# A change to a kernel

A Trainium2 kernel in raw Bass. Each change is traced through the code before it is run; then its result is given, and at the end why.

## The inputs

From the reference program:

~~~python
D_MODEL = 1024
BATCH = 1
SEQ = 256
DEPTH = 2
GRID_W = 64
CTX_LEN = 256
N_MIXERS = 3
MIX_CONV = 0
MIX_ATTN = 1
MIX_MLSTM = 2
NORM_EPS = 1e-6
FFN_HIDDEN = 2816
CONV_WIDTH = 3
ATTN_HEAD_DIM = 128
ATTN_Q_HEADS = D_MODEL // ATTN_HEAD_DIM
ATTN_KV_HEADS = 2
ATTN_GROUP = ATTN_Q_HEADS // ATTN_KV_HEADS
ATTN_Q_DIM = ATTN_Q_HEADS * ATTN_HEAD_DIM
ATTN_KV_DIM = ATTN_KV_HEADS * ATTN_HEAD_DIM
ATTN_QKV_DIM = ATTN_Q_DIM + 2 * ATTN_KV_DIM
Q_BLOCK = 128
ROPE_THETA = 10000.0
MLSTM_HEADS = 4
MLSTM_DV = D_MODEL // MLSTM_HEADS
MLSTM_DK = MLSTM_DV // 2
MLSTM_CHUNK = 64
MLSTM_KD = MLSTM_HEADS * MLSTM_DK
MLSTM_N_GATES = 4 * MLSTM_HEADS
MLSTM_KVG_DIM = MLSTM_KD + D_MODEL + MLSTM_N_GATES
MLSTM_IN_DIM = MLSTM_KVG_DIM + MLSTM_KD + D_MODEL
N_MEM = 256
D_MIX = D_MODEL
SB_HEADS = 8
SB_HEAD_DIM = (D_MIX // 2) // SB_HEADS
SB_WIDTH = SB_HEADS * SB_HEAD_DIM
SB_BLOCK = 128
RET_HEADS = 4
RET_HEAD_DIM = (D_MIX // 2) // RET_HEADS
RET_WIDTH = RET_HEADS * RET_HEAD_DIM
def setup_inputs(seed=0):
    out = dict(first_inputs(seed))
    for name, value in second_inputs(seed + 1).items():
        if name != "x":
            out[name + "_2"] = value
    return out
def setup_inputs(seed=0):
    import zlib
    import numpy as np
    out = dict(_drawn_inputs(seed))
    spreads = {}
    factors = {'attn_q_g': 6.551,
     'attn_k_g': 6.704,
     'mix_norm_2': 3.548,
     'sb_norm_2': 4.801,
     'ret_norm_2': 5.603,
     'xa_norm_2': 8.0,
     'mem_norm_2': 7.642,
     'peer_norm_2': 8.139,
     'final_norm_2': 32.161}
    for name, (base, spread) in spreads.items():
        noise = np.random.default_rng([zlib.crc32(name.encode()), seed]).standard_normal(out[name].shape)
        drawn = base * np.exp(spread * noise) if base else spread * noise
        out[name] = jnp.asarray(drawn.astype(out[name].dtype))
    for name, factor in factors.items():
        out[name] = (out[name] * factor).astype(out[name].dtype)
    return out
~~~

## The kernel

This version passes the check below. Parts that the changes do not touch are left out, as marked.

~~~python
from contextlib import ExitStack, contextmanager
import numpy as np
P = 128
D = 1024
KD = D // P
TOK = 256
F = 2816
KF = F // P
SLOTS = 4
MOD_UNITS = 144
MOD_TILE = [3, 0, 4, 5, 1, 6, 2, 7]
MOD_BY_PE, MOD_BY_DVE = (1, 4, 6), (0, 2, 3, 5, 7)
# ... lines 13 to 46 left out
LAYER_VECS = 40
# ... lines 48 to 64 left out
    def next(self, k=1):
        self.n += k
        return self.at(self.n)
# ... lines 68 to 84 left out
def two_blocks(nc, io):
# ... lines 86 to 90 left out
    with ctx:
# ... lines 92 to 105 left out
        layer_vecs = sb("layer_vecs", LAYER_VECS)
# ... lines 107 to 174 left out
        x2 = area.take("x2", KD * TOK, k=KD)
        h2 = area.take("h2", KD * TOK, k=KD)
        squares2 = h2
# ... lines 178 to 230 left out
        h2_hi = h2_area.take("h2_hi", KD * TOK, f32r, k=KD)
        h2_lo = h2_area.take("h2_lo", KD * TOK, f32r, k=KD)
# ... lines 233 to 260 left out
        after = P * len(MIX_CONSTS)
# ... lines 262 to 266 left out
        ps = [ps_pairs[n // 2][:, n % 2 * 512:(n % 2 + 1) * 512] for n in range(8)]
# ... lines 268 to 292 left out
        for name in [
# ... lines 294 to 305 left out
            "squared", "gathered", "summed", "rooted", "inverted", "scale_ready", "scaled", "normed",
            "key_scale", "tile_high", "tile_low",
# ... lines 308 to 326 left out
        S = sems
# ... lines 328 to 454 left out
        def _(pe):
# ... lines 456 to 492 left out
            def wait(name, k=1):
                pe.wait_ge(S[name], T[name].next(k))
# ... lines 495 to 780 left out
            for layer in range(LAYERS):
# ... lines 782 to 789 left out
                h, rows = pair(h2_hi, h2_lo), pair_rows(h2_hi, h2_lo)
# ... lines 791 to 913 left out
                for u in range(4):
                    for c in query_tiles(u):
                        if c == 15:
                            wait("tile_low", KD)
# ... lines 918 to 983 left out
                if layer == LAYERS - 1:
                    for s in range(2):
                        for k in range(KD):
                            pe.matmul(ps[4 + 2 * s + k // 4][:, k % 4 * P:(k % 4 + 1) * P], x2[:, k, s * P:(s + 1) * P], ident,
# ... lines 988 to 1008 left out
        def _(act):
            T = tallies()
            all_t = list(T.values())
            def wait(name, k=1):
                act.wait_ge(S[name], T[name].next(k))
            def refill():
# ... lines 1015 to 1020 left out
                act.activation(high[:, slot * UNIT:(slot + 1) * UNIT], raw[:, slot * UNIT:(slot + 1) * UNIT], ACT.Copy)\
# ... lines 1022 to 1034 left out
            def residual_squares(x, sq, cols, units, table=True, gained=None):
                if table:
                    act.preload_act_table_set("sqrt_and_others")
                for o in range(KD):
# ... lines 1039 to 1042 left out
                    if gained:
                        hi, gain_at = gained
                        act.activation(hi[:, o, :], x[:, o, :], ACT.Copy, scale=gain_at(o))                            .then_inc(S["normed"], 1)
# ... lines 1046 to 1051 left out
            def shift(layer, sub, streams):
                wait("vectors_ready")
                for k in range(KD):
                    for cols, stream in streams:
                        wait("scaled")
# ... lines 1057 to 1059 left out
            def high_of(hi, whole=h2):
                for k in range(KD):
                    wait("scaled")
                    act.activation(hi[:, k, :], whole[:, k, :], ACT.Copy).then_inc(S["normed"], 1)
# ... lines 1064 to 1086 left out
            def to_sbuf(outs, func=ACT.Copy, first=0):
# ... lines 1088 to 1091 left out
            def rows_to_sbuf(outs, units, bank=0):
                used(units)
                for s, out in enumerate(outs):
                    act.activation(out, ps[bank + s][:, 0:out.shape[-1]], ACT.Copy).then_inc(S["evacuated"], 1)
            def softmax_heads(items, scale, keys, out, n_out, ahead=None):
                def flip(n):
                    wait("flipped")
                    act.activation(probs_t[:, n % 2, 0:keys], ps[2 + n % 2][:, 0:keys], ACT.Copy)\
                        .then_inc(S["flip_copied"], 1)
                def result(n):
                    wait("pv_ready")
                    act.activation(out(*items[n]), ps[4 + n % 2][:, 0:n_out * P].rearrange("p (o t) -> p o t", o=n_out),
                                   ACT.Copy).then_inc(S["o_copied"], 1)
# ... lines 1105 to 1130 left out
            act.activation(sum_row, ps[7][0:1, :], ACT.Copy).then_inc(S["row_kept"], 1)
            for s in range(SLOTS):
                act.wait_ge(raw_full[s], 16)
                act.activation(high[:, s * UNIT:(s + 1) * UNIT], raw[:, s * UNIT:(s + 1) * UNIT], ACT.Copy)\
# ... lines 1135 to 1138 left out
            def layer_gain(first):
                return lambda k: layer_vecs[:, first + k:first + k + 1]
# ... lines 1141 to 1154 left out
            activate_tiles(KD, ACT.Copy, 512, 2 * HALF)
# ... lines 1156 to 1161 left out
            def heads_to_sbuf(parts, first):
                for u, (out, squared) in enumerate(parts):
                    bank = unpaired(ps[(first + u) % 4][:, 0:out.shape[-1]])
                    wait("unit_used")
                    act.activation(by_halves(out), bank, ACT.Copy)
# ... lines 1167 to 1180 left out
            for s in range(4):
                act.activation(av[:, s, :], ps[2 + s][:, 0:KVH * HD], ACT.Copy).then_inc(S["evacuated"], 1)
# ... lines 1183 to 1187 left out
            ffn(1, 2, LAT, one, (None, None), x2, squares0, (h2_hi, lambda k: vecs2[:, k:k + 1]))
            whole = slice(0, TOK)
            for layer in range(LAYERS):
# ... lines 1191 to 1201 left out
                used(4)
                T["evacuated"].next(20)
                for c in range(4):
                    used(1)
                    wait("evacuated")
                    act.activation(r_g[:, c, :], r_g[:, c, :], ACT.Silu).then_inc(S["gate_ready"], 1)
                act.preload_act_table_set("natural_log_exp_and_others")
                for hd in range(SBH):
                    wait("z_ready")
                    act.activation(z[:, hd * SPAN:(hd + 1) * SPAN], ps[hd % 4][:, 0:SPAN], ACT.Copy, scale=SBD ** -0.5)\
                        .then_inc(S["z_copied"], 1)
                for half in range(2):
                    wait("z_copied", 4)
                    part = slice(half * 4 * SPAN, (half + 1) * 4 * SPAN)
                    act.activation(soft[:, part], z[:, part], ACT.Abs).then_inc(S["act_step"], 1)
                    wait("act_step")
                    act.activation(soft[:, part], soft[:, part], ACT.Exp, scale=-1.0).then_inc(S["act_step"], 1)
                    wait("act_step")
                    act.activation(soft[:, part], soft[:, part], ACT.Ln, bias=1.0).then_inc(S["soft_ready"], 1)
                def memory_keys(c, bank):
                    wait("unit_used")
                    act.activation(by_halves(x_k[:, c, :]), unpaired(ps[bank][:, 0:TOK]), ACT.Copy).then_inc(S["evacuated"], 1)
                    refill()
                def memory_values(half, banks):
                    used(4)
                    for s, n in enumerate(banks):
                        act.activation(x_v[:, s, half * 512:(half + 1) * 512], ps[n][:, :], ACT.Copy)\
                            .then_inc(S["evacuated"], 1)
                for c in range(3):
                    memory_keys(c, 4 + c)
                for hd in range(SBH):
                    wait("stick_arg")
                    part = stick[:, hd * SPAN:(hd + 1) * SPAN]
                    act.activation(part, part, ACT.Relu, scale=-1.0).then_inc(S["act_step"], 1)
                    wait("act_step")
                    act.activation(part, part, ACT.Exp, scale=-1.0).then_inc(S["stick_exp"], 1)
                memory_keys(3, 7)
                memory_keys(4, 6)
                act.preload_act_table_set("sqrt_and_others")
                wait("broken_o")
                for c in range(2):
                    ins = act.activation(squares2[:, 2 * c:2 * c + 2, :], ps[4 + c][:, :].rearrange("p (c t) -> p c t", c=2),
                                         ACT.Square)
                ins.then_inc(S["squared"], 1)
                for c in range(2):
                    act.activation(heads_o[:, 2 * c:2 * c + 2, :], ps[4 + c][:, :].rearrange("p (c t) -> p c t", c=2),
                                   ACT.Copy)
                wait("ret_o")
                for c in range(2):
                    mm = act.activation(r_qk[:, 2 * c:2 * c + 2, :], ps[6 + c][:, :].rearrange("p (c t) -> p c t", c=2),
                                        ACT.Copy)
                mm.then_inc(S["mean_ready"], 1)
                wait("head_summed")
                act.activation(head_roots[:, 0:16], ps[0][:, 0:16], ACT.Sqrt, bias=eps, scale=1.0 / SBD)\
                    .then_inc(S["head_rooted"], 1)
                memory_keys(5, 4)
                wait("centred")
                act.activation(squares2[:, 0:4, :], r_qk[:, 0:4, :], ACT.Square).then_inc(S["squared"], 1)
                memory_keys(6, 5)
                wait("head_summed", 2)
                act.activation(head_roots[:, 16:24], ps[0][:, 16:24], ACT.Sqrt, bias=eps, scale=1.0 / HD)\
                    .then_inc(S["head_rooted"], 1)
                memory_keys(7, 6)
                memory_values(0, (4, 5))
                memory_values(1, (6, 0))
                T["evacuated"].next(12)
                residual_squares(x2, squares2, whole, 1, table=False, gained=(h2_hi, layer_gain(16)))
                to_sbuf([x_q[:, c, :] for c in range(5)])
                roots(whole)
                act.preload_act_table_set("exp_and_others")
                to_sbuf([x_q[:, c, :] for c in range(5, KD - 1)], first=5)
                T["evacuated"].next(8)
                def last_queries():
                    wait("unit_used")
                    act.activation(by_halves(x_q[:, KD - 1, :]), unpaired(ps[(KD - 1) % 4][:, 0:TOK]), ACT.Copy)\
                        .then_inc(S["evacuated"], 1)
                    refill()
                softmax_heads([(hd, qt) for hd in range(XH) for qt in range(2)], lambda n: query_scale[:, n % 2:n % 2 + 1], TOK,
                              lambda hd, qt: x_o_hi[:, 2 * hd:2 * hd + 2, qt * P:(qt + 1) * P], 2, last_queries)
                residual_squares(x2, squares2, whole, 1, gained=(mixed_hi, layer_gain(32)))
# ... lines 1282 to 1288 stand in the diff
                        act.activation(by_halves(p_q_hi[:, c, :]), unpaired(ps[c % 4][:, 0:TOK]), ACT.Copy)\
                            .then_inc(S["evacuated"], 1)
                        refill()
                        if u == 1:
                            for k in range(2 * (c - 5), 2 * (c - 5) + 2):
                                tile_high(k)
                    if u == 0:
                        roots(whole)
                        wait("key_scale")
                    wait("unit_used")
                    for s in range(2):
                        act.activation(scores[:, s, 4 * u:4 * u + 4, :],
                                       ps[key_bank(u) + s][:, :].rearrange("p (c k) -> p c k", c=4), ACT.Copy,
                                       scale=key_scale[:, s:s + 1])\
                            .then_inc(S["evacuated"], 1)
                    refill()
                T["evacuated"].next(24)
                def held(j, refilled=True):
                    wait("unit_used")
                    if refilled and j % 2 == 0:
                        wait(f"spilled{j // 2 % 2}", 16)
                    act.activation(by_halves(acts_out[:, j % 4, :]), unpaired(ps[j % 2][:, 0:TOK]), ACT.Gelu)\
                        .then_inc(S["gelu_done"], 1)
                    T["gelu_done"].next()
                    refill()
                def spill(j, pair):
                    act.wait_ge(S["gelu_done"], T["gelu_done"].value())
                    act.dma_start(acts_dram[pair], acts_out[:, j % 4 - 1:j % 4 + 1, :]).then_inc(S[f"spilled{j // 2 % 2}"], 16)
                wait("x2_stored", 16)
                for j in range(4):
                    held(j, False)
                    if j % 2:
                        spill(j, j // 2)
                with repeat(act, ROUTING // 4 - 3, all_t, {"unit_used": 4, "gelu_done": 4, "spilled0": 16, "spilled1": 16}) as i:
                    for j in range(4):
                        held(j)
                        if j % 2:
                            spill(j, i * 2 + (2 + j // 2))
                wait("best_ready")
                act.activation(choice[:, 2, :], choice[:, 2, :], ACT.Exp).then_inc(S["gate_exp"], 1)
                for j in range(ROUTING - 8, ROUTING):
                    held(j)
                    if j % 2:
                        spill(j, j // 2)
                for a, out in ((2, gates_of), (0, picked[:, 1, :]), (1, picked[:, 0, :])):
                    wait("choice_flipped")
                    act.activation(out, ps[4 + a][:, 0:TOK], ACT.Copy).then_inc(S["picked_ready"], 1)
                def keep_spread(g, first):
                    wait("spread")
                    sums = ps_pairs[1 + g % 2][:, :].rearrange("p (q n a) -> p a n q", q=SPREAD, a=2)
                    act.activation(weight_of[:, :, bass.ds(first, SPREAD)], sums[:, 0], ACT.Copy).then_inc(S["spread_kept"], 1)
                with repeat(act, TRIPS, all_t, {"unit_used": TRIP, "gelu_done": TRIP, "spread": TRIP_GROUPS,
                                                "spilled0": 4 * TRIP, "spilled1": 4 * TRIP}) as i:
                    for j in range(TRIP):
                        held(j)
                        if j % 2:
                            spill(j, i * (TRIP // 2) + (ROUTING // 2 + j // 2))
                        if j in SPREAD_BEHIND:
                            g = SPREAD_BEHIND.index(j)
                            keep_spread(g, i * (SPREAD * TRIP_GROUPS) + SPREAD * g)
                for n in range(2):
                    T[f"spilled{n}"].next(16)
                with repeat(act, NK // 4 - 4, all_t, {"unit_used": 4}):
                    used(4)
                act.dma_start(x2, x2_dram).then_inc(S["x2_back"], 16)
                if layer == LAYERS - 1:
                    act.dma_start(gain_rows, io["final_rows"]).then_inc(S["gain_loaded"], 16)
                act.preload_act_table_set("sqrt_and_others")
                if layer == LAYERS - 1:
                    used(12)
                    break
                used(15)
                wait("rows_done")
                for half in range(2):
                    act.activation(y_rows[:, 0, half * 512:(half + 1) * 512], ps[4 + half][:, :], ACT.Copy)\
                        .then_inc(S["rows_copied"], 1)
                wait("unit_used")
                act.activation(y_rows[:, 1, 0:512], ps[6][:, :], ACT.Copy).then_inc(S["rows_copied"], 1)
                refill()
                for b in range(4):
                    T["residual_added"].next()
                    act.wait_ge(S["residual_added"], T["residual_added"].value(2))
                    for k in (2 * b, 2 * b + 1):
                        act.activation(h2_hi[:, k, :], x2[:, k, :], ACT.Copy,
                                       scale=vecs2[:, LAYER_VECS + k:LAYER_VECS + k + 1])\
                            .then_inc(S["normed"], 1)
                    act.activation(squares0[:, 2 * b:2 * b + 2, :], x2[:, 2 * b:2 * b + 2, :], ACT.Square)\
# ... lines 1376 to 1388 left out
            for s in range(2):
                act.wait_ge(S["row_gained"], 2 * s + 1)
                wait("row_inverted")
                act.activation(rows_out[:, s, 0:512], y_rows[:, s, 0:512], ACT.Copy, scale=row_inverse[:, s:s + 1])\
                    .then_inc(S["left_ready"], 1)
        @block.vector
        def _(dve):
            T = tallies()
            all_t = list(T.values())
            def wait(name, k=1):
                dve.wait_ge(S[name], T[name].next(k))
# ... lines 1400 to 1436 left out
            def lower(lo, whole, hi):
                return dve.tensor_tensor(lo, whole, hi.bitcast(f32), ALU.subtract)
            def low_parts(units):
                for _ in range(units):
# ... lines 1441 to 1443 left out
                    lower(low[:, col], raw[:, col], high[:, col]).then_inc(S["low_ready"], 1)
            def product_tiles(n, t, split=True, late=None):
# ... lines 1446 to 1450 left out
                def products(f, j):
# ... lines 1452 to 1461 left out
                    lower(lo[:, j, :], product[:, f % 2, 0:t], hi[:, j, :]).then_inc(S["product_ready"], 1)
# ... lines 1463 to 1538 left out
            def add_gained(parts, first):
                for o in range(KD):
                    wait("unit_used")
                    total = unpaired(ps[4 + o % 2][:, 0:TOK])
                    mark(dve.tensor_tensor(total, total, by_halves(x2[:, o, :]), ALU.add))
                    settle()
                    dve.tensor_copy(by_halves(x2[:, o, :]), total).then_inc(S["residual_added"], 1)
                    wait("normed")
                    dve.scalar_tensor_tensor(out=by_halves(parts[1][:, o, :]), in0=total,
                                             scalar=layer_vecs[:, first + o:first + o + 1],
# ... lines 1549 to 1554 left out
            def softmax_heads(count, scale, keys, parts, n_out):
# ... lines 1556 to 1561 left out
                def lower_result(n):
                    wait("o_copied")
                    hi, lo = parts(n)
                    lower(lo, ps[4 + n % 2][:, 0:n_out * P].rearrange("p (o t) -> p o t", o=n_out), hi)\
# ... lines 1566 to 1630 left out
            def modulated(layer, sub, cols, streams, **first):
# ... lines 1632 to 1640 left out
                T["scaled"].next(KD * len(streams))
                norm(x1, h1, cols, lambda k: [(c, gain_col(layer, sub, k, s)) for c, s in streams], "scaled", split, **first)
# ... lines 1643 to 1680 left out
            for k in range(KD):
# ... lines 1682 to 1685 left out
                lower(up_lo[:, k, :], conv_in[:, k, :], up_hi[:, k, :]).then_inc(S["conv_done"], 1)
# ... lines 1687 to 1746 left out
            ffn(1, 2, LAT, one, (None, None), x2, squares0, (h2_hi, h2_lo), kept_low=True)
            assert T["high_ready"].n == UNITS_1 + SLOTS
            whole = slice(0, TOK)
            def plain(x, parts, first, h=h2):
                def split(k):
                    wait("normed")
                    lower(parts[1][:, k, :], h[:, k, :], parts[0][:, k, :]).then_inc(S["split"], 1)
                T["scaled"].next(KD)
                norm(x, h, whole, lambda k: [(whole, layer_vecs[:, first + k:first + k + 1])], "scaled", split)
            for layer in range(LAYERS):
                mark(dve.tensor_copy(layer_vecs[:, :], vecs2[:, layer * LAYER_VECS:(layer + 1) * LAYER_VECS]))
# ... lines 1758 to 1802 left out
                T["scaled"].next(KD)
                def mem_low(k):
                    wait("normed")
                    lower(mem_lo[:, k, :], mem[:, k, :], mem_hi[:, k, :]).then_inc(S["split"], 1)
                for k in range(KD):
                    dve.scalar_tensor_tensor(out=mem[:, k, :], in0=mem_raw[:, k, :], scalar=layer_vecs[:, 24 + k:25 + k],
                                             in1=ps[7][:, 0:TOK], op0=ALU.mult, op1=ALU.mult).then_inc(S["scaled"], 1)
# ... lines 1810 to 1819 left out
                settle()
                diag = lambda t, hd: t[:, hd * SPAN:(hd + 1) * SPAN].rearrange("p (b t) -> p b t", b=3)[:, 0:3:2, :]
                mask = mix_const("causal").rearrange("p (b t) -> p b t", b=1).to_broadcast([P, 2, P])
                for half in range(2):
                    wait("soft_ready")
                    part = slice(half * 4 * SPAN, (half + 1) * 4 * SPAN)
                    mark(dve.scalar_tensor_tensor(out=soft[:, part], in0=stick[:, part], scalar=-1.0, in1=soft[:, part],
                                                  op0=ALU.mult, op1=ALU.subtract))
                    settle()
                    for hd in range(4 * half, 4 * half + 4):
                        dve.tensor_tensor(diag(soft, hd), diag(soft, hd), mask, ALU.mult).then_inc(S["stick_in"], 1)
                for hd in range(SBH):
                    wait("stick_summed")
                    col = slice(hd * SPAN, (hd + 1) * SPAN)
                    dve.tensor_tensor(stick[:, col], ps[hd % 4][:, 0:SPAN], z[:, col], ALU.add).then_inc(S["stick_arg"], 1)
                for hd in range(SBH):
                    wait("stick_exp")
                    ins = dve.tensor_tensor(diag(stick, hd), diag(stick, hd), mask, ALU.mult)
                ins.then_inc(S["broken"], 1)
                for hd in range(RH):
                    wait("ret_scored")
                    col = slice(hd * SPAN, (hd + 1) * SPAN)
                    dve.tensor_tensor(decayed[:, col], ps[hd][:, 0:SPAN], decay[:, col], ALU.mult)\
                        .then_inc(S["ret_decayed"], 1)
                wait("head_rooted")
                dve.reciprocal(head_inverse[:, 0:16], head_roots[:, 0:16]).then_inc(S["head_inverted"], 1)
                wait("head_summed", 2)
                for c in range(2):
                    ins = dve.scalar_tensor_tensor(out=r_qk[:, 2 * c:2 * c + 2, :],
                                                   in0=ps[2 + c][:, :].rearrange("p (g t) -> p g t", g=2), scalar=-1.0 / HD,
                                                   in1=r_qk[:, 2 * c:2 * c + 2, :], op0=ALU.mult, op1=ALU.add)
                ins.then_inc(S["centred"], 1)
                T["centred"].next()
                wait("head_scaled")
                stick_banks, ret_banks = (1, 7), (2, 3)
                def in_bank(banks, c):
                    return ps[banks[c // 2]][:, c % 2 * TOK:(c % 2 + 1) * TOK]
                for rounded in (True, False):
                    for c in range(4):
                        mark(dve.scalar_tensor_tensor(out=mixed_hi[:, c, :] if rounded else in_bank(stick_banks, c),
                                                      in0=heads_o[:, c, :], scalar=layer_vecs[:, 8 + c:9 + c],
                                                      in1=in_bank(stick_banks, c), op0=ALU.mult, op1=ALU.mult))
                wait("head_rooted")
                dve.reciprocal(head_inverse[:, 16:24], head_roots[:, 16:24]).then_inc(S["head_inverted"], 1)
                settle()
                for c in range(4):
                    mark(lower(mixed_lo[:, c, :], in_bank(stick_banks, c), mixed_hi[:, c, :]))
                T["head_summed"].next()
                wait("head_scaled")
                for c in range(4):
                    mark(dve.scalar_tensor_tensor(out=in_bank(ret_banks, c), in0=r_qk[:, c, :],
                                                  scalar=layer_vecs[:, 12 + c:13 + c], in1=in_bank(ret_banks, c),
                                                  op0=ALU.mult, op1=ALU.mult))
                settle()
                wait("gate_ready", 4)
                for rounded in (True, False):
                    for c in range(4):
                        mark(dve.tensor_tensor(mixed_hi[:, 4 + c, :] if rounded else in_bank(ret_banks, c),
                                               in_bank(ret_banks, c), r_g[:, c, :], ALU.mult))
                settle()
                for c in range(4):
                    ins = lower(mixed_lo[:, 4 + c, :], in_bank(ret_banks, c), mixed_hi[:, 4 + c, :])
                ins.then_inc(S["mixed_ready"], 1)
                add_gained((h2_hi, h2_lo), 16)
                wait("rooted")
                mark(dve.reciprocal(query_scale, roots_of[:, 0:2]))
                settle()
                mark(dve.tensor_scalar(query_scale, query_scale, 256 ** -0.5, None, ALU.mult))
                settle()
                T["unit_used"].next(8)
                softmax_heads(8, lambda n: query_scale[:, n % 2:n % 2 + 1], TOK, lambda n: [part[:, n // 2 * 2:n // 2 * 2 + 2, n % 2 * P:(n % 2 + 1) * P]
                                                              for part in (x_o_hi, x_o_lo)], 2)
                add_gained((mixed_hi, mixed_lo), 32)
                T["evacuated"].next(24 + 20)
                T["unit_used"].next(20)
                evacuated = T["evacuated"].n
                T["evacuated"].next(24)
                def split_query(c):
                    dve.wait_ge(S["evacuated"], T["evacuated"].at(evacuated + tile_out(c)))
                    lower(by_halves(p_q_lo[:, c, :]), unpaired(ps[c % 4][:, 0:TOK]), by_halves(p_q_hi[:, c, :]))\
# ... lines 1900 to 1906 stand in the diff
                        for c in (between or {}).get(next(step), ()):
                            split_query(c)
                        settle()
                    for r in range(2):
                        lo = slice(8 * r, 8 * r + 8)
                        hold()
                        for g in groups:
                            mark(dve.max(values(g)[:, lo], src(g)))
                        end()
                        hold()
                        for g in groups:
                            mark(dve.max_index(where(g)[:, lo], values(g)[:, lo], src(g)))
                        end()
                        if r == 0:
                            hold()
                            for g in groups:
                                mark(dve.match_replace(out=src(g), in_to_replace=values(g)[:, lo], in_values=src(g),
                                                       imm_value=-3.0e38))
                            end()
                def best_keys(u, between=None):
                    dve.wait_ge(S["evacuated"], T["evacuated"].at(evacuated + scores_out(u, 1)))
                    best_16(lambda g: top[:, g[0], g[1], :], lambda g: scores[:, g[0], g[1], :],
                            lambda g: top_i[:, g[0], g[1], :], [(s, c) for s in range(2) for c in range(4 * u, 4 * u + 4)], between)
                for c in range(4):
                    split_query(c)
                wait("rooted")
                dve.reciprocal(inverse_of[:, 0:2], roots_of[:, 0:2]).then_inc(S["inverted"], 1)
                dve.reciprocal(key_scale, roots_of[:, 0:2]).then_inc(S["key_scale"], 1)
# ... lines 1935 to 1946 stand in the diff
                split_query(8)
                best_keys(0, {1: (9,), 2: (10,), 3: (11,), 4: (12,)})
                best_keys(1, {0: (13,), 2: (14,), 3: (15,)})
                best_keys(2)
                best_keys(3)
                top_p, top_f, half_f = [ps[n][:, :] for n in (4, 5, 6)]
                mark(dve.tensor_copy(top_p, top.rearrange("p s c a -> p (s c a)")))
                mark(dve.tensor_copy(top_f, top_i.rearrange("p s c a -> p (s c a)")))
                settle()
                halves = top.rearrange("p s (h a) k -> p (s h) a k", a=2)
                halves_p, half_i = [part.rearrange("p (g a k) -> p g a k", a=2, k=PK) for part in (top_p, top_f)]
                mark(dve.tensor_tensor(cand, halves[:, :, 0, :].rearrange("p g (a o) -> p g a o", o=1).to_broadcast([P, 16, PK, PK]),
                                       halves_p[:, :, 1, :].rearrange("p g (o b) -> p g o b", o=1).to_broadcast([P, 16, PK, PK]),
                                       ALU.add))
                settle()
                best_pg = best_p.rearrange("p (g k) -> p g k", g=16)
                best_16(lambda g: best[:, g, :], lambda g: cand[:, g, :, :].rearrange("p a b -> p (a b)"),
                        lambda g: best_pg[:, g, :], range(16))
                gates = choice[:, 2, :].rearrange("p (g k) -> p g k", g=16)
                dve.tensor_tensor(gates, best, best[:, :, 0:1].to_broadcast([P, 16, PK]), ALU.subtract)\
                    .then_inc(S["best_ready"], 1)
                mark(dve.tensor_scalar(half_u[:, 0, :], best_p, 4, None, ALU.logical_shift_right))
                mark(dve.tensor_scalar(half_u[:, 1, :], best_p, 15, None, ALU.bitwise_and))
                settle()
                mark(dve.tensor_copy(half_f, half_u.rearrange("p a t -> p (a t)")))
                settle()
                rank = const("iota")[:, 0:PK].rearrange("p (o a) -> p o a", o=1).to_broadcast([P, TOK, PK])
                flat = match.rearrange("p g k a -> p (g k) a")
                for a in range(2):
                    mark(dve.tensor_tensor(flat, half_f[:, a * TOK:(a + 1) * TOK].rearrange("p (n o) -> p n o", o=1).to_broadcast([P, TOK, PK]),
                                           rank, ALU.is_equal))
                    settle()
                    mark(dve.tensor_tensor(match, match, half_i[:, :, a, :].rearrange("p g (o a) -> p g o a", o=1)
                                           .to_broadcast([P, 16, PK, PK]), ALU.mult))
                    settle()
                    mark(dve.tensor_reduce(choice[:, a, :], flat, AX.X, ALU.add))
                    settle()
                wait("gate_exp")
                total = stats[:, 16:32]
                mark(dve.tensor_reduce(total, gates, AX.X, ALU.add))
                settle()
                mark(dve.reciprocal(total, total))
                settle()
                dve.tensor_tensor(gates, gates, total.rearrange("p (g o) -> p g o", o=1).to_broadcast([P, 16, PK]), ALU.mult)\
                    .then_inc(S["choice_ready"], 1)
                T["high_ready"].next(UNITS_POOL)
                wait("picked_ready", 3)
                gates = ps[6][:, :].rearrange("p (a t) -> p a t", a=2)
                mark(dve.tensor_tensor(gates[:, 0, :], gates[:, 0, :], gates_of.bitcast(f32), ALU.subtract))
                mark(dve.tensor_copy(gates[:, 1, :], gates_of.bitcast(f32)))
                mark(dve.tensor_copy(ps[7][:, 0:P], const("iota")))
                settle()
                wide, gated = [P, 2, SPREAD, P], [P, SPREAD, 2, P]
                iota = ps[7][:, 0:P].rearrange("p (a q n) -> p a q n", a=1, q=1).to_broadcast(wide)
                def hot(g, first):
                    def across(tile, shape):
                        return tile[:, :, bass.ds(first, SPREAD)].rearrange("p a (q n) -> p a q n", n=1).to_broadcast(shape)
                    wait("spread")
                    dve.tensor_tensor(hot_rows[:, 0:2 + g % 2:1 + g % 2], iota, across(picked, wide), ALU.is_equal)\
                        .then_inc(S["rows_ready"], 1)
                    wait("rows_ready")
                    each = gates[:, :, bass.ds(first, SPREAD)].rearrange("p a (q n) -> p q a n", n=1)
                    dve.tensor_tensor(hot_gated[:, g % 2],
                                      hot_rows[:, 0].bitcast(f32).rearrange("p q (a n) -> p q a n", a=1).to_broadcast(gated),
                                      each.to_broadcast(gated), ALU.mult).then_inc(S["hot_ready"], 1)
                def collect(g, first):
                    wait("spread_kept")
                    sums = ps_pairs[1 + g % 2][:, :].rearrange("p (q n a) -> p a n q", q=SPREAD, a=2)
                    out = weight_of[:, :, bass.ds(first, SPREAD)]
                    dve.tensor_tensor(out, sums[:, 1], out, ALU.add).then_inc(S["spread_copied"], 1)
                    T["spread_copied"].next()
                hold()
                with repeat(dve, TRIPS, all_t, {"spread": TRIP_GROUPS, "hot_ready": TRIP_GROUPS, "rows_ready": TRIP_GROUPS,
                                                "spread_kept": TRIP_GROUPS, "spread_copied": TRIP_GROUPS}) as i:
                    for g in range(TRIP_GROUPS + 1):
                        token = i * (SPREAD * TRIP_GROUPS) + SPREAD * g
                        if g < TRIP_GROUPS:
                            hot(g, token)
                        if g:
                            collect(g - 1, token - SPREAD)
                        if g < TRIP_GROUPS:
                            wait("hot_ready")
                def weigh(m, j):
# ... lines 2030 to 2035 left out
                    lower(weighed_lo[:, b, :], weighed[:, b, :], weighed_hi[:, b, :]).then_inc(S["weighted"], 1)
# ... lines 2037 to 2062 left out
                def next_tiles(b):
                    for k in (2 * b, 2 * b + 1):
                        lower_gained(k, x2[:, k, :], (h2_hi, h2_lo),
                                     vecs2[:, LAYER_VECS + k:LAYER_VECS + k + 1])
                for b in range(4):
                    wait("rows_flipped")
                    dve.tensor_tensor(x2[:, 2 * b:2 * b + 2, :], ps[b][:, :].rearrange("p (k t) -> p k t", k=2),
                                      x2[:, 2 * b:2 * b + 2, :], ALU.add).then_inc(S["residual_added"], 1)
# ... lines 2071 to 2235 left out
~~~

## The check

Each version is built for the chip and then run in the instruction-level simulator with its race detector on. The run must end, and the outputs must be finite and agree with the reference within bounds. A version can fail by a data race, a semaphore race, a deadlock, NaN or inf, wrong values, a read of memory that it has not written, or a refusal by the build. The simulator fills memory that was never written with NaN and refuses most reads of bytes that still belong to an earlier tile.

## Change 1, to the kernel above

~~~diff
--- before.py
+++ after.py
@@ -1282,7 +1282,8 @@
                 act.dma_start(x2_dram, x2).then_inc(S["x2_stored"], 16)
                 def tile_high(k):
                     wait("scaled")
-                    act.activation(h2_hi[:, k, :], h2[:, k, :], ACT.Copy).then_inc(S["tile_high"], 1)
+                    act.activation(h2_hi[:, k, :], ps[6][:, k % 2 * TOK:(k % 2 + 1) * TOK], ACT.Copy)\
+                        .then_inc(S["tile_high"], 1)
                 for u in range(4):
                     for c in query_tiles(u):
                         wait("unit_used")
@@ -1900,7 +1901,7 @@
                         .then_inc(S["split"], 1)
                 def tile_low(k):
                     wait("tile_high")
-                    lower(h2_lo[:, k, :], h2[:, k, :], h2_hi[:, k, :]).then_inc(S["tile_low"], 1)
+                    lower(h2_lo[:, k, :], ps[6][:, k % 2 * TOK:(k % 2 + 1) * TOK], h2_hi[:, k, :]).then_inc(S["tile_low"], 1)
                 def best_16(values, src, where, groups, between=None):
                     step = iter(range(5))
                     def end():
@@ -1935,12 +1936,13 @@
                 wait("scale_ready")
                 for c in range(4, 8):
                     split_query(c)
-                    for k in range(2 * c - 8, 2 * c - 6):
-                        dve.scalar_tensor_tensor(out=h2[:, k, :], in0=x2[:, k, :], scalar=layer_vecs[:, 32 + k:33 + k],
-                                                 in1=ps[7][:, 0:TOK], op0=ALU.mult, op1=ALU.mult).then_inc(S["scaled"], 1)
                     if c > 4:
                         tile_low(2 * c - 10)
                         tile_low(2 * c - 9)
+                    for k in range(2 * c - 8, 2 * c - 6):
+                        dve.scalar_tensor_tensor(out=ps[6][:, k % 2 * TOK:(k % 2 + 1) * TOK], in0=x2[:, k, :],
+                                                 scalar=layer_vecs[:, 32 + k:33 + k], in1=ps[7][:, 0:TOK],
+                                                 op0=ALU.mult, op1=ALU.mult).then_inc(S["scaled"], 1)
                 tile_low(6)
                 tile_low(7)
                 T["scaled"].next(KD)
~~~

### Trace

1. The hunks.
- Hunk 1 (ScalarE, `tile_high`): the source changes from `h2[:, k, :]` to `ps[6][:, k % 2 * TOK:(k % 2 + 1) * TOK]`. The wait on `scaled` and the increment of `tile_high` stay.
- Hunk 2 (VectorE, `tile_low`): the same source change; it waits on `tile_high` and increments `tile_low`.
- Hunk 3 (VectorE loop, c = 4..7): the scaled tile goes to a half of `ps[6]` instead of `h2[:, k, :]`, and the writes move behind the two `tile_low` calls. `scaled` is incremented as before.

2. Shapes and legality. TOK = 256, so even k uses columns 0:256 and odd k columns 256:512 of `ps[6]`, 512 fp32 columns, one 2 KiB bank. Both halves span 128 partitions. In `lower`, the only PSUM input is `ps[6]`; `h2_hi` is in SBUF. In `scalar_tensor_tensor`, the only PSUM input is `ps[7]`, and the fp32 output is a 4-byte write. All three operands are legal.

3. Can the engines block each other? VectorE order after the change:
- c=4: split_query(4), write k=0, write k=1 (`scaled` +1, +2).
- c=5: split_query(5), tile_low(0), tile_low(1), write 2, write 3.
- c=6: split_query(6), tile_low(2), tile_low(3), write 4, write 5.
- c=7: split_query(7), tile_low(4), tile_low(5), write 6, write 7; then tile_low(6), tile_low(7).

ScalarE at u=1 evacuates query c, then runs tile_high(2(c-5)) and tile_high(2(c-5)+1): k=0,1 at c=5, k=6,7 at c=8. `query_tiles` is left out. tile_high(0,1) needs only the c=4 writes. tile_low(0,1) needs tile_high(0,1), which follows evacuation 5. tile_high(2,3) follows evacuation 6 and needs the c=5 writes, which need only tile_low(1) ahead of them. The last trip chains alike: tile_high(6,7) follows evacuation 8, and split_query(8) comes after tile_low(7). The printed waits form no cycle, and the counts are unchanged.

4. ScalarE's read against the next overwrite. Write k=2 replaces columns 0:256, which tile_high(0) read. `wait("tile_high")` in tile_low(0) and tile_low(1) precedes it, and the increments ride on the activations themselves. So both ScalarE reads complete before writes 2 and 3. The same holds for 4, 5 and 6, 7.

5. Do two engines meet in bank 6 at once? tile_high(0) waits for `scaled` base+1 only, the completion of write k=0. Write k=1 is the very next VectorE instruction, with no wait, and targets columns 256:512. ScalarE then reads columns 0:256 of the same bank. Is anything else holding tile_high(0) back? It follows `wait("unit_used")` and evacuation 5, driven by TensorE; no printed line ties those to write k=1. At c=5 it is the same: after evacuating query 6 and its refill, ScalarE's `wait("scaled")` for k=2 covers only write 2, so it may start reading while write 3 runs. The Trainium skill, page "PSUM — Partial Sum Buffer", states that two engines on one bank × quadrant collide even at disjoint columns, and that guarding goes by bank, not address. This pair is unordered.

6. The read side. tile_low(0) waits for `tile_high` base+1 and reads columns 0:256 of bank 6 on VectorE. tile_high(1) is next on ScalarE and reads columns 256:512; its `scaled` wait is already met by then. Both are released by the end of tile_high(0), so they overlap. The same page counts a ScalarE read against a VectorE read as a collision. This recurs for the pairs (2,3), (4,5), (6,7), in both layers. In the old code both reads were of SBUF `h2`.

7. Same-engine reuse. tile_low(0) reads columns 0:256; write k=2 overwrites them two instructions later. tile_low(1) reads columns 256:512, and write k=3 follows after one intervening instruction. No `settle()` or wait on `tile_low` lies between. This is a write after read on VectorE without a semaphore; the Trainium skill does not say that such a pair is safe. It is a second unordered candidate of the same kind.

8. Other users of bank 6. ScalarE reads `ps[key_bank(u) + s]` for the scores; `key_bank` and TensorE's key matmuls are left out, so an overlap there cannot be judged. `half_f` in `ps[6]` is written after `best_keys(3)`, far behind tile_low(7). Each read half is written first under `scaled`, so no unwritten bytes are read. Any later reader of `h2` itself lies in omitted lines.

9. Weighing. Legality, counts and liveness hold. The unordered ScalarE and VectorE accesses to bank 6 in steps 5 and 6 lack an ordering on every schedule and come first, in layer 0 at k=0,1. Step 7 follows, and step 8 is only possible. The version is expected to fail with a data race, a PSUM bank conflict on `ps[6]`.

Verdict before the run: it fails with a data race (chance of passing: 6 in 100).

### Result

The version failed with a data race.

~~~text
PsumBankConflict: PSUM bank conflict (core 0): Activation READ(bank3) and the earlier DVE WRITE(bank3) both use PSUM bank 6, partitions 0-31, and nothing orders them: the earlier instruction is DVE instruction #2123 and engine Activation is only synchronized with DVE instructions through #2122.
Prior Instruction I-26164 : DVE TensorScalarPtr out=[dt.float32@bank3_set+256:[[1024, 128], [1, 256]]] in=[dt.float32@x2_77_set+256:[[2048, 128], [1, 256]], dt.float32@layer_vecs_set+33:[[40, 128], [1, 1]], dt.float32@bank3_set+512:[[1024, 128], [1, 256]]] op0=AluOpType.mult reverse0=False op1=AluOpType.mult reverse1=False apply_transpose=False is_tensor_scalar_addr=False is_scalar_tensor_tensor=True is_tensor_tensor_scan=False negate_second_output=False  update:S[scaled]++1
Current Instruction I-19992 : ACT Activation wait:S[scaled]>=97 out=[dt.float32r@h2_hi_119_set:[[2048, 128], [1, 256]]] in=[dt.float32@bank3_set:[[1024, 128], [1, 256]], 0, 1, 0] func=ActivationFunctionType.Copy  update:S[tile_high]++1
~~~

## Trying a fix

Step 5 found this fault: DVE #2123 is the `scaled` write of k=1 into `bank3_set+256`, and Activation's `S[scaled]>=97` covers only #2122, k=0. Step 6 names the same slip between reads. A repair can hand over bank 6 by pairs, in both directions.

~~~diff
--- before.py
+++ after.py
@@ -1282,5 +1282,6 @@
                 act.dma_start(x2_dram, x2).then_inc(S["x2_stored"], 16)
                 def tile_high(k):
-                    wait("scaled")
+                    if k % 2 == 0:
+                        wait("scaled", 2)
                     act.activation(h2_hi[:, k, :], ps[6][:, k % 2 * TOK:(k % 2 + 1) * TOK], ACT.Copy)\
                         .then_inc(S["tile_high"], 1)
@@ -1901,5 +1902,6 @@
                         .then_inc(S["split"], 1)
                 def tile_low(k):
-                    wait("tile_high")
+                    if k % 2 == 0:
+                        wait("tile_high", 2)
                     lower(h2_lo[:, k, :], ps[6][:, k % 2 * TOK:(k % 2 + 1) * TOK], h2_hi[:, k, :]).then_inc(S["tile_low"], 1)
                 def best_16(values, src, where, groups, between=None):
~~~

Both writes of a pair now end before ScalarE reads, and both ScalarE reads end before VectorE reads or overwrites. Each pair needs only the pair before it, so no cycle arises, and eight counts per layer remain on both semaphores. The overwrite behind `tile_low` stays on one in-order engine, as with `in_bank` in the `rounded` loop. The main risk is a left-out TensorE key matmul in bank 6 for u=1, which the first fault could hide. Chance of passing: 77 in 100.

The patched version failed with a data race.

~~~text
RaceCondition: Single-core race (core 0)
WRITE(bank3) without proper synchronization with prior op READ(bank3) which is DVE instruction #2125, but this WRITE is only synchronized with DVE instructions through #2123.
Prior Instruction I-26160 : DVE TensorTensor wait:S[tile_high]>=2 out=[dt.float32r@h2_lo_120_set:[[2048, 128], [1, 256]]] in=[dt.float32@bank3_set:[[1024, 128], [1, 256]], dt.float32@h2_hi_119_set:[[2048, 128], [1, 256]]] op=AluOpType.subtract  update:S[tile_low]++1
[cut]
~~~

### A second try, on top of the first

The first fault is gone and another that it hid, step 7's candidate, shows. The message is cut before it names the writing instruction. DVE #2122 and #2123 write k=0 and k=1, `split_query(5)` is #2124, and `tile_low(0)` is the prior read #2125. `tile_low(1)` is #2126 and the write of k=2 into the same half is #2127. The latest VectorE point that came back through `tile_high` is #2123, which matches the message, so the unnamed WRITE is likely #2127. Change 1 set this off by reusing two halves for eight tiles. The write of k=3 over the read of `tile_low(1)`, and every later pair, has the same slip. A repair can wait for both `tile_low` completions ahead of each rewritten pair. `settle()` would not serve, since these subtractions increment `tile_low` and carry no `mark`.

~~~diff
--- before.py
+++ after.py
@@ -1942,4 +1942,5 @@
                         tile_low(2 * c - 10)
                         tile_low(2 * c - 9)
+                        wait("tile_low", 2)
                     for k in range(2 * c - 8, 2 * c - 6):
                         dve.scalar_tensor_tensor(out=ps[6][:, k % 2 * TOK:(k % 2 + 1) * TOK], in0=x2[:, k, :],
@@ -1948,4 +1949,5 @@
                 tile_low(6)
                 tile_low(7)
+                T["tile_low"].next(2)
                 T["scaled"].next(KD)
                 split_query(8)
~~~

VectorE waits for 2, 4 and 6 `tile_low` increments at c=5, 6 and 7, all already issued by itself, so no cycle arises. The added `next(2)` brings its tally to 8 per layer, which layer 1 needs. `wait("rows_ready")` shows the same engine waiting on its own semaphore. The remaining risks are a left-out tally of `tile_low` on VectorE and a left-out key matmul in bank 6 for u=1. Chance of passing: 77 in 100.

The patched version passed the check.

The runs confirm both faults: the pairwise waits removed the bank conflict, and `wait("tile_low", 2)` the race behind it. The last patch cures both in the simulator; it was not run on a chip. It keeps the tiles in `ps[6]` but gives up overlap within a pair. The hunk in `tile_low`, against two reads meeting, was not tested alone. That `settle()` would not serve is a guess, as its lines are left out. The first try took the in-order engine as enough, as in the `in_bank` loop; the second run refused that for the tiles in `ps[6]`. Why the check accepts the `in_bank` loop cannot be told from the printed lines, since `mark` is left out.

## Why change 1 failed

The deciding rule comes from the Trainium skill, page "PSUM — Partial Sum Buffer": two engines on one bank × quadrant collide even at disjoint columns. For the second fault the check asks that VectorE overwrite the halves of `ps[6]` that `tile_low` has read only once that read is known to be complete; queue order did not suffice here.

In the original kernel the tiles lay in SBUF `h2`, where a wait per tile suffices, and each k had its own columns, so none was overwritten within the loop.

A chip would be harmed by the first fault whenever the accesses overlap: the page states `PSUM_COLLISION` and mostly wrong data for a colliding read, while a write that collided only with a read landed intact (not run). For the second fault only the check's verdict is shown, so on a chip the wait for `tile_low` may be more than is needed.

The trace in hindsight. Steps 5 and 7 decided it, and both hold: the first run failed on the one, the second on the other. Step 6's read-against-read collision was not shown by a run of its own; in the patched version both `tile_high` reads of a pair end before its `tile_low` reads start. Step 3 rested on the left-out `query_tiles`, step 8 on `key_bank` and later readers of `h2`. The patched version still uses bank 6 and no longer puts the scaled tiles in `h2`, so those doubts close for the simulator.

To carry over. When tiles handed from one engine to another move from SBUF into halves of one PSUM bank, check that every access the other engine makes to that bank in the same quadrants, the neighbouring half included, is ordered either before the read or after it. A per-tile semaphore orders addresses, not banks. Where the halves are reused, check also that each overwrite is ordered after the last read of the old tile; here queue order on one engine was not enough for the check.
